# A change to a kernel

A Trainium2 kernel in Tile. Each change is traced through the code before it is run; then its result is given, and at the end why.

## The inputs

From the reference program:

~~~python
D_MODEL = 1024
BATCH = 1
SEQ = 256
DEPTH = 1
CTX_LEN = 256
GRID_W = 64
EPS = 1e-6
ATT_HEADS = 8
ATT_KV_HEADS = 2
ATT_GROUP = ATT_HEADS // ATT_KV_HEADS
HEAD_DIM = 128
ROPE_PAIRS_PER_AXIS = HEAD_DIM // 4
ROPE_THETA = 10000.0
Q_BLOCK = 128
GLA_HEADS = 4
GLA_DK = 64
GLA_DV = 128
GLA_RANK = 16
GLA_TAU = 16.0
GLA_CHUNK = 64
HY_WIDTH = 512
HY_ORDER = 2
HY_BANDS = 16
HY_EMB = 1 + 2 * HY_BANDS
HY_FFN = 64
HY_DECAY_SLOW = -math.log(1e-2) / 1.5
HY_DECAY_FAST = -math.log(1e-2) / 0.3
N_EXPERTS = 16
N_GROUPS = 4
EXPERTS_PER_GROUP = N_EXPERTS // N_GROUPS
TOP_K = 2
D_EXPERT = 512
N_BRANCH = 3
ATT_Q_W = ATT_HEADS * HEAD_DIM
ATT_KV_W = ATT_KV_HEADS * HEAD_DIM
GLA_K_W = GLA_HEADS * GLA_DK
GLA_V_W = GLA_HEADS * GLA_DV
KV_SPLITS = (ATT_KV_W, ATT_KV_W, GLA_K_W, GLA_V_W, 2 * GLA_RANK)
REST_SPLITS = (ATT_Q_W, GLA_K_W, GLA_V_W, 3 * HY_WIDTH, N_BRANCH * D_MODEL)
N_KV_COLS = sum(KV_SPLITS)
N_IN = N_KV_COLS + sum(REST_SPLITS)
DEPTH_2 = 2
PLE_DIM = 256
def setup_inputs(seed=0):
    out = dict(first_inputs(seed))
    for name, value in second_inputs(seed + 1).items():
        if name != "x":
            out[name + "_2"] = value
    return out
def setup_inputs(seed=0):
    import zlib
    import numpy as np
    out = dict(_drawn_inputs(seed))
    spreads = {}
    factors = {'q_norm_g': 8.0,
     'k_norm_g': 8.0,
     'gla_ba': 8.0,
     'gla_norm_g': 5.134,
     'hy_conv_b': 4.454,
     'hy_pos_b1': 8.0,
     'hy_sin_freq': 8.0,
     'hy_pos_b2': 5.719,
     'hy_decay': 2.85,
     'ab_q_norm_2': 8.0,
     'ab_kv_norm_2': 8.0,
     'c_subln_2': 8.0,
     'ffn_conv_b_2': 8.0}
    for name, (base, spread) in spreads.items():
        noise = np.random.default_rng([zlib.crc32(name.encode()), seed]).standard_normal(out[name].shape)
        drawn = base * np.exp(spread * noise) if base else spread * noise
        out[name] = jnp.asarray(drawn.astype(out[name].dtype))
    for name, factor in factors.items():
        out[name] = (out[name] * factor).astype(out[name].dtype)
    return out
~~~

## The kernel

This version passes the check below. Parts that the changes do not touch are left out, as marked.

~~~python
import math
from contextlib import ExitStack
import numpy as np
import concourse.bass as bass
import concourse.tile as tile
from concourse import mybir
F32 = mybir.dt.float32
F32R = mybir.dt.float32r
I32 = mybir.dt.int32
AF = mybir.ActivationFunctionType
OP = mybir.AluOpType
AX = mybir.AxisListType.X
PSUM = bass.MemoryType.PSUM
N = 256
D = 1024
# ... lines 16 to 29 left out
def shape_constants():
# ... lines 31 to 33 left out
    same = (s // 64) == (t // 64)
# ... lines 35 to 49 left out
    one["slots"] = np.tile(np.arange(64)[None, :] / 16, (128, 2))
# ... lines 51 to 86 left out
    lnc = np.where(cnt > 0, np.log(np.maximum(cnt, 1)), -1e30).reshape(2, 128, 256)
    one["lnc"] = lnc.transpose(1, 0, 2).reshape(128, 512)
    cols, groups, at, n = {}, {}, [], 0
    for g, names in CGROUPS.items():
        start = n
        for k in names.split():
            v = np.asarray(one[k], dtype=f32)
            cols[k] = (g, slice(n - start, n - start + v.shape[1]))
            at.append(v)
            n += v.shape[1]
        groups[g] = slice(start, n)
# ... lines 98 to 106 left out
def lay_out(I):
# ... lines 108 to 113 left out
    ak = w_in[:, 0:256].reshape(D, 2, 128)[:, :, eo].reshape(D, 256)
    aq = w_in[:, 1312:2336].reshape(D, 8, 128)[:, :, eo].reshape(D, 1024)
# ... lines 116 to 127 left out
    wg, wu, wd = (I["moe_w_" + k][0] for k in ("gate", "up", "down"))
    out["moe_gu"] = np.concatenate([pack(np.concatenate([wg[e], wu[e]], 1), 2, 1024) for e in range(N_EXP)], 0)
    out["moe_down"] = np.concatenate([pack(wd[e], 2, 1024) for e in range(N_EXP)], 0)
    ab = I["ab_w_in_2"][0]
    out["ab_a"] = pack(ab[:, :1536], 4, 512)
    out["ab_c"] = pack(ab[:, 1536:], 4, 336)
    out["ab_q"] = pack(I["ab_w_q_up_2"][0], 3, 384)
    out["ab_kv"] = pack(I["ab_w_kv_up_2"][0], 2, 1024)
    out["ab_out"] = pack(I["ab_w_out_2"][0], 4, 512)
    out["c_qkv"] = pack(I["c_w_qkv_2"][0], 4, 512)
    out["c_out"] = pack(I["c_w_out_2"][0], 4, 512)
    for i in range(2):
# ... lines 140 to 143 left out
        out[f"ple_proj{i}"] = pack(I["ple_w_proj_2"][i], 2, 1024)
# ... lines 145 to 153 left out
    for i in range(2):
        par[f"fconv_w{i}"] = np.stack([feat(I["ffn_conv_w_2"][i, j]) for j in range(3)], 1).reshape(128, 66)
        par[f"fconv_b{i}"] = feat(I["ffn_conv_b_2"][i])
        for k in ("ln_mix", "ln_ffn"):
# ... lines 158 to 174 left out
    for i in range(2):
        for k in ("ln_mix", "ln_ffn"):
# ... lines 177 to 179 left out
for _i in range(2):
    PAR += [(f"fconv_w{_i}", 66), (f"fconv_b{_i}", 22)]
    for _k in ("ln_mix", "ln_ffn"):
# ... lines 183 to 185 left out
def offsets(spec):
    out, n = {}, 0
    for k, w in spec:
        out[k] = slice(n, n + w)
        n += w
    return out, n
PCOLS, NPAR = offsets(PAR)
ROWS = {"row_a": offsets(ROW_A), "row_b": offsets(ROW_B)}
def stream_order():
    o = []
# ... lines 196 to 203 stand in the diff
    add("w_aq", 0, 4, 4, 512)
    add("w_gkq", 0, 2, 4, 512)
    add("w_gv", 0, 2, 4, 512)
    add("w_ga", 0, 1, 8, 32, "")
    m2 = 0
    for b in range(3):
# ... lines 210 to 221 left out
                add("w_br_gla" if b == 1 else "w_br_hy", j, j + 1, 4, 512, "c")
                add("mod2", m2, m2 + 2, 1, 2048, None)
                m2 += 2
    halves("w_out")
    for e in range(N_EXP + 1):
        if e < N_EXP:
# ... lines 228 to 245 stand in the diff
            if j in range(1, 10):
                add(f"ffn_down{i}", j - 1, j, 2, 1024)
        add(f"ffn_down{i}", 9, 11, 2, 1024)
        add(f"ple_gate{i}", 0, 4, 4, 512)
    return o
BUFS = {"u8": 19, "u4": 8, "u2": 6, "u1": 3, "uh": 4, "us": 7}
# ... lines 252 to 255 left out
class Side:
    def __init__(self):
        self.jobs = []
    def add(self, gen):
        self.jobs.append(gen)
        return gen
    def tick(self, n=1):
        for _ in range(n):
            for g in list(self.jobs):
                if next(g, self) is self:
                    self.jobs.remove(g)
    def finish(self, g):
        while g in self.jobs:
            self.tick()
def program(ctx, tc, A, out, dump=None):
    nc = tc.nc
    dump = dump or (lambda *a: None)
    ctx.enter_context(tc.manual_schedule())
    sb = ctx.enter_context(tc.tile_pool(name="sb", bufs=1))
    pp = ctx.enter_context(tc.tile_pool(name="pp", bufs=8, space=PSUM))
    V, S, G, P = nc.vector, nc.scalar, nc.gpsimd, nc.tensor
    uid = [0]
    def T(shape, name, dt=F32, tag=None):
        n = 4
        for s in shape[1:]:
            n *= s
        if tag is None:
            for t, lim in (("us", 128), ("uh", 512), ("u1", 1024), ("u2", 2048), ("u4", 4096), ("u8", 8192)):
                if n <= lim:
                    tag = t
                    break
        uid[0] += 1
        t = sb.tile(list(shape), dt, tag=tag, bufs=BUFS.get(tag, 1), name=f"{name}{uid[0]}")
        return t
    def T2(shape, name):
        n = 4 * math.prod(shape[1:])
        if n > 4096:
            return T(shape, name + "H", F32R), T(shape, name + "L", F32R)
        t = T([shape[0], 2, *shape[1:]], name, F32R)
        return t[:, 0], t[:, 1]
    def PS(name="ps"):
        uid[0] += 1
        t = pp.tile([128, 512], F32, tag="ps", bufs=8, name=f"{name}{uid[0]}")
        return t
    def mm3(ps, aH, aL, bH, bL, start, stop):
        P.matmul(ps, aH, bH, start=start, stop=False)
        P.matmul(ps, aH, bL, start=False, stop=False)
        P.matmul(ps, aL, bH, start=False, stop=stop)
    def split(h, l, src):
        S.activation(h, src, AF.Copy)
        V.tensor_tensor(l, src, h, op=OP.subtract)
    def bcast(ap, cols):
        return bass.AP(tensor=ap.tensor, offset=ap.offset, ap=[[0, 128], [1, cols]])
    def rsqrt(v, n, tag="us"):
        y = T([128, n], "rs", tag=tag)
# ... lines 311 to 319 left out
    raws, halves = {}, {}
    pos = {"raw": 0, "split": 0, "take": 0}
    def load(depth=None):
        at = order[pieces[min(pos["take"], len(pieces) - 1)][0]][0]
        while pos["raw"] < len(order) and len(raws) < (depth or RAW.get(at, RAW[None])):
# ... lines 325 to 327 left out
            nc.sync.dma_start(t.rearrange("p k c -> p (k c)"), A[name][b])
            raws[i] = t
            pos["raw"] += 1
    def stream():
        load()
        here = pieces[pos["take"]][0]
        while pos["split"] < len(pieces) and len(halves) <= AHEAD.get(order[here][0], AHEAD[None]):
            i, u = pieces[pos["split"]]
# ... lines 336 to 338 left out
            if cut is not None:
# ... lines 340 to 347 left out
                halves[i, u] = T2(list(w.shape), "w")
                split(*halves[i, u], w)
                if u == n - 1:
                    raws.pop(i)
                    load()
            pos["split"] += 1
    def take(name, b, u=0):
        i, v = pieces[pos["take"]]
        assert order[i][:2] == (name, b) and u == v, (order[i], v, name, b, u)
        stream()
        pos["take"] += 1
        return halves.pop((i, u)) if order[i][4] is not None else raws.pop(i)
    side = Side()
    def lin_tok(name, first, nk, xs, mts, cols, evac, tick=0, sub=None, cut=2, hold=0, ready=None):
        ps = {m: PS() for m in mts}
        at, n, kept = 0, nk * cut, []
        def go(m, w, at, last):
            c = sub.get(m, cols) if sub else cols
            kt = w[0].shape[1]
            for k in range(kt):
                h, l = xs(at + k, m)
                mm3(ps[m][:, :c], h, l, w[0][:, k, :c], w[1][:, k, :c], at + k == 0, last and k == kt - 1)
            if last:
                evac(m, ps[m])
        for i in range(n):
            w = take(name, first + i // cut, i % cut)
            if i == 0 and ready:
                ready(mts[0])
            for m in mts[:1] if i < hold else mts:
                go(m, w, at, i == n - 1)
            if i < hold:
                kept.append((w, at))
            at += w[0].shape[1]
            if i == min(hold, n) - 1:
                for m in mts[1:]:
                    if ready:
                        ready(m)
                    for w, a in kept:
                        go(m, w, a, i == n - 1 and a == kept[-1][1])
                kept = []
            if i % cut == cut - 1:
                side.tick(tick)
    def lin_feat(wh, wl, j, x, ps):
        kt = wh.shape[1]
        c = slice(j * 128, j * 128 + 128)
        for k in range(kt):
            h, l = x(k)
            mm3(ps, wh[:, k, c], wl[:, k, c], h, l, k == 0, k == kt - 1)
    def feat_block(name, b, x, per=1):
        for u in range(2):
            wh, wl = take(name, b, u)
            for j in range(per):
                g = u * per + j
                if g % 2 == 0:
                    ps = PS()
                lin_feat(wh, wl, j, x, ps[:, (g % 2) * 256:(g % 2) * 256 + 256])
                if g % 2:
                    yield ps
# ... lines 406 to 433 left out
    ident = C("ident")
# ... lines 435 to 438 left out
    st = {}
# ... lines 440 to 444 left out
        V.tensor_scalar(k, k, magic, None, op0=OP.subtract)
# ... lines 446 to 450 left out
    def hy_filters():
# ... lines 452 to 497 left out
        ab = []
# ... lines 499 to 601 left out
    def by_k(pair):
        return lambda k: (pair[0][:, k], pair[1][:, k])
    def xs_of(pair):
        def f(k, m):
            c = slice(m * 128, m * 128 + 128)
            return pair[0][:, k, c], pair[1][:, k, c]
        return f
# ... lines 609 to 615 left out
    def soft_rows(ps, n, scale, bias_scale):
        mx = T([128, 1], "mx")
        V.tensor_reduce(mx, ps, axis=AX, op=OP.max)
# ... lines 619 to 622 left out
        S.activation(e, ps, AF.Exp, bias=nb, scale=scale, accum_out=sm)
        rs = T([128, 1], "rsum")
        V.reciprocal(rs, sm)
        return e, rs
    def attention():
# ... lines 628 to 660 left out
        vH, vL = T2([128, 4, 256], "v")
# ... lines 662 to 677 left out
        qT = []
# ... lines 679 to 689 left out
        probs, pts = {}, {}
        def scores(u):
# ... lines 692 to 697 left out
            e, rs = soft_rows(ps, 512, sc, sc)
            V.tensor_scalar(e, e, rs, None, op0=OP.mult)
            probs[u] = e
        def turn(u):
# ... lines 702 to 708 left out
            pH, pL = pts[h]
            split(pH[:, :, m], pL[:, :, m], ps.rearrange("p (k t) -> p k t", k=4))
        def weigh(h):
            ps = PS()
            pH, pL = (t.rearrange("p k m t -> p k (m t)") for t in pts.pop(h))
# ... lines 714 to 748 left out
    wh, wl = take("w_ga", 0)
    ps = PS()
# ... lines 751 to 754 left out
    def gla():
# ... lines 756 to 793 left out
        ps = PS()
# ... lines 795 to 819 left out
        def direction(d):
            w, Sf = "fb"[d], states[:, d]
            for i in ((0, 1), (1, 0))[d]:
# ... lines 823 to 827 left out
                qk, ke = T([128, 2, 256], "qk"), T([128, 256], "ke")
# ... lines 829 to 843 left out
                qa = T([128, 4, 512], "gqa", F32R)
# ... lines 845 to 897 left out
        yH, yL = T2([128, 4, 256], "yg")
# ... lines 899 to 926 left out
    def hyena_cols():
        uc = st["uc"] = [T([128, 4, 256], "uc") for _ in range(3)]
        cw = Pc("conv_w").rearrange("p (j c) -> p j c", j=3)
        for b in range(6):
# ... lines 931 to 938 left out
            side.tick()
    def hyena():
        load_consts("fwd", S)
        load_consts("inv", S)
        fH, fL = T2([128, 2, 512], "fwd")
        split(fH, fL, C("fwd").rearrange("p (m f) -> p m f", m=2))
        invH, invL = T2([128, 4, 256], "inv")
        split(invH, invL, C("inv").rearrange("p (k t) -> p k t", k=4))
        zH, zL = T2([128, 2, 512], "z")
        x1 = T([128, 2, 512], "x1t")
        for m in range(2):
            ps = PS()
            for c in range(4):
                P.transpose(ps[:, c * 128:c * 128 + 128], st["uc"][2][:, c, m * 128:m * 128 + 128], ident)
            split(zH[:, m], zL[:, m], ps)
            ps = PS()
            for c in range(4):
                P.transpose(ps[:, c * 128:c * 128 + 128], st["uc"][0][:, c, m * 128:m * 128 + 128], ident)
            S.activation(x1[:, m], ps, AF.Copy)
        yield
        for o in range(2):
            YH, YL = T2([128, 4, 512], "Y")
            sp = st["spec"][o]
            sC, sD = sp[:, 0], sp[:, 1]
            for ft in range(2):
                pr, pi = PS(), PS()
                for ps, b in ((pr, 0), (pi, 256)):
                    for m in range(2):
                        c = slice(b + ft * 128, b + ft * 128 + 128)
                        mm3(ps, fH[:, m, c], fL[:, m, c], zH[:, m], zL[:, m], m == 0, m == 1)
# ... lines 969 to 978 left out
                split(YH[:, ft], YL[:, ft], a)
                split(YH[:, 2 + ft], YL[:, 2 + ft], c)
                yield
            if o == 0:
                zH, zL = T2([128, 2, 512], "z")
                for m in range(2):
                    ps = PS()
                    for k in range(4):
                        c = slice(m * 128, m * 128 + 128)
                        mm3(ps, invH[:, k, c], invL[:, k, c], YH[:, k], YL[:, k], k == 0, k == 3)
                    z = T([128, 512], "zt")
                    V.tensor_tensor(z, ps, x1[:, m], op=OP.mult)
                    split(zH[:, m], zL[:, m], z)
                yield
            else:
                yH, yL = T2([128, 4, 256], "yh")
                st["yhy"] = (yH, yL)
                for c2 in range(2):
                    ps = PS()
                    for a in range(2):
                        c = slice((2 * c2 + a) * 128, (2 * c2 + a) * 128 + 128)
                        for k in range(4):
                            mm3(ps[:, a * 256:a * 256 + 256], YH[:, k, c], YL[:, k, c], invH[:, k], invL[:, k], k == 0, k == 3)
                    y = T([128, 2, 256], "yt")
                    V.tensor_tensor(y, ps.rearrange("p (a t) -> p a t", a=2), st["uc"][1][:, 2 * c2:2 * c2 + 2], op=OP.mult)
                    split(yH[:, 2 * c2:2 * c2 + 2], yL[:, 2 * c2:2 * c2 + 2], y)
        dump("yhyH", yH)
        dump("yhyL", yL)
    side.finish(hyf)
    hyj0 = hyena()
    def start(g, after):
        while after in side.jobs or (g is hyj0 and "uc" not in st):
            yield
        yield from g
    glj = side.add(start(glj, att))
    hyj = side.add(start(hyj0, glj))
    acc2, mod2 = {}, []
    def mod_block(i):
        hf, k = divmod(i, 8)
        w = take("mod2", i)
# ... lines 1019 to 1021 left out
        if k == 7:
            r = T([128, 512], "mrow")
            S.activation(r, acc2.pop(hf), AF.Copy)
# ... lines 1025 to 1029 left out
            for q in range(2):
                t = T([128, D], "mod2")
                for n in range(2):
                    S.activation(t[:, n * 512:n * 512 + 512], ps[2 * q + n], AF.Copy)
                mod2.append(t)
    bm = T([128, 2, 512], "bm")
    for hf in range(2):
        for j in range(4):
            S.dma_start(bm[32 * j:32 * j + 1, hf], A["b_mod2"][:, hf * 2048 + j * 512:hf * 2048 + j * 512 + 512])
    msum = mH = mL = None
    n_mod = 0
    for b, br in ((2, "att"), (1, "gla"), (0, "hy")):
        if br == "gla":
            hyena_cols()
        g = T([128, 8, 256], "gate")
        for j in range(4):
            ps, = feat_block("w_brg", 4 * b + j, by_k(hs[0]))
            S.activation(g[:, 2 * j:2 * j + 2], ps.rearrange("p (a t) -> p a t", a=2), AF.Copy)
# ... lines 1048 to 1050 left out
            side.tick()
# ... lines 1052 to 1054 left out
        side.finish({"att": att, "gla": glj, "hy": hyj}[br])
        y = st["y" + br]
        ys = y.__getitem__ if br == "att" else by_k(y)
        if br == "hy":
            mH, mL = T2([128, 8, 256], "m")
        per = 2 if br == "att" else 4
        for i in range(8 // per):
            for j, ps in enumerate(feat_block("w_br_" + br, i, ys, per // 2)):
                c = slice(per * i + 2 * j, per * i + 2 * j + 2)
# ... lines 1064 to 1067 left out
                if br == "hy":
                    split(mH[:, c], mL[:, c], msum[:, c])
            side.tick()
# ... lines 1071 to 1076 left out
    dump("mH", mH)
    gate1, shift2, scale2, gate2 = mod2
    def lin_sq(name, xs, evac, between=None):
        ps = {(m, n): PS() for m in range(2) for n in range(2)}
        kept = []
        def go(m, n, kk, w):
            for k in range(2):
                h, l = xs(kk + k, m)
                mm3(ps[m, n], h, l, w[0][:, k], w[1][:, k], kk + k == 0, kk + k == 7)
# ... lines 1086 to 1094 stand in the diff
        for w in kept:
            go(1, *w)
        evac(1, [ps[1, n] for n in range(2)])
    load_row("row_b")
    g2n = T([128, D], "g2n")
    S.dma_start(g2n, bcast(A["norm2_g"], D))
    V.scalar_tensor_tensor(scale2, scale2, 1.0, g2n, op0=OP.add, op1=OP.mult)
    x1 = T([128, 2, D], "x1")
    xt = T([128, 2, D], "x")
    S.dma_start(xt, A["x"].rearrange("(m p) d -> p m d", p=128))
    h2H, h2L = T2([128, 2, D], "h2")
    h2T = T([128, 8, 256], "h2T")
    h2s = {}
    def ev_out(m, ps):
        for n in range(2):
            c = slice(n * 512, n * 512 + 512)
# ... lines 1111 to 1113 left out
        j = T([128, D], "junk2")
        S.activation(j, x1[:, m], AF.Square, accum_out=ss)
        V.tensor_scalar(ss, ss, 1 / D, 1e-6, op0=OP.mult, op1=OP.add)
        r = rsqrt(ss, 1)
        h = T([128, D], "h2")
        V.scalar_tensor_tensor(h, x1[:, m], r, scale2, op0=OP.mult, op1=OP.mult)
        V.tensor_tensor(h, h, shift2, op=OP.add)
        h2s[m] = h
    lin_sq("w_out", xs_of((mH, mL)), ev_out)
    load(RAW["moe_gu"])
    dump("x1", x1)
    psr = PS()
    rw = Pc("router_w").rearrange("p (k e) -> p k e", k=8)
    for m in range(2):
        c = slice(m * 128, m * 128 + 128)
        for k4 in range(2):
            ps = PS()
            for k in range(4):
                P.transpose(ps[:, k * 128:k * 128 + 128], h2s[m][:, (4 * k4 + k) * 128:(4 * k4 + k) * 128 + 128], ident)
            S.activation(h2T[:, 4 * k4:4 * k4 + 4, c], ps.rearrange("p (k t) -> p k t", k=4), AF.Copy)
# ... lines 1134 to 1137 left out
        return T(shape, name, tag="us")
    sc = R(E3, "scores")
    S.activation(sc.rearrange("p m e -> p (m e)"), psr[:, :32], AF.Tanh, scale=0.5)
    for m in range(2):
        S.activation(h2H[:, m], h2s[m], AF.Copy)
    V.tensor_scalar(sc, sc, 0.5, 0.5, op0=OP.mult, op1=OP.add)
# ... lines 1144 to 1151 left out
    V.tensor_reduce(gs, pr, axis=AX, op=OP.max)
# ... lines 1153 to 1155 left out
        V.tensor_reduce(mx, v, axis=AX, op=OP.max)
        p = R(shape, "fp")
        V.tensor_tensor(p, v, mx.unsqueeze(2).to_broadcast(shape), op=OP.is_equal)
        V.tensor_tensor(p, p, prio.unsqueeze(1).to_broadcast(shape), op=OP.mult)
        V.tensor_reduce(mx, p, axis=AX, op=OP.max)
        V.tensor_tensor(p, p, mx.unsqueeze(2).to_broadcast(shape), op=OP.is_equal)
# ... lines 1162 to 1166 left out
    V.tensor_tensor(sel, sel, ing, op=OP.mult)
    V.tensor_scalar(ing, ing, big, -big, op0=OP.mult, op1=OP.add)
    V.tensor_tensor(sel, sel, ing, op=OP.add)
# ... lines 1170 to 1173 left out
    V.tensor_tensor(mask, oh1, oh2, op=OP.add)
    V.tensor_tensor(gates, mask, sc, op=OP.mult)
    den = R([128, 2], "den")
    V.tensor_reduce(den, gates, axis=AX, op=OP.add)
    V.reciprocal(den, den)
    V.tensor_tensor(gates, gates, den.unsqueeze(2).to_broadcast(E3), op=OP.mult)
    dump("gates", gates)
    ps = PS()
    P.matmul(ps[:, 0:16], C("up"), mask[:, 0], start=True, stop=True)
    P.matmul(ps[:, 16:32], C("up"), mask[:, 1], start=True, stop=False)
# ... lines 1184 to 1195 left out
    with tc.If(full > CAP):
# ... lines 1197 to 1201 left out
        for e in range(N_EXP):
            def fetch(k, i):
                t = fw[turn[0] % 3]
                turn[0] += 1
                nc.sync.dma_start(t.rearrange("p k c -> p (k c)"), A["moe_" + k][i])
# ... lines 1207 to 1214 left out
            for m in range(2):
# ... lines 1216 to 1219 left out
                for k in range(4):
                    P.transpose(ps[:, k * 128:k * 128 + 128], hf[:, k * 128:k * 128 + 128], ident)
                S.activation(ht, ps, AF.Copy)
            ws = [fetch("down", 2 * e + i) for i in range(2)]
            for n in range(2):
                for m in range(2):
                    ps = fps[m]
                    for k in range(4):
                        P.matmul(ps, hts[m][:, k * 128:k * 128 + 128], ws[k // 2][:, k % 2, n * 512:n * 512 + 512], start=k == 0, stop=k == 3)
# ... lines 1229 to 1232 left out
    V.tensor_scalar(keep, most, float(CAP), None, op0=OP.is_le)
    V.tensor_scalar(gates, gates, keep, None, op0=OP.mult)
    pa = [[PS("pa") for _ in range(2)] for _ in range(2)]
    for m in range(2):
        for n in range(2):
            P.matmul(pa[m][n], ident, x1[:, m, n * 512:n * 512 + 512], start=True, stop=False)
    g2 = T([128, 512], "g2")
    for n in range(2):
        S.activation(g2[n * 64:n * 64 + 64], gate2[n * 64:n * 64 + 64, n * 512:n * 512 + 512], AF.Copy)
    grouped = {}
    def gather(e):
# ... lines 1244 to 1246 left out
                V.tensor_scalar(dp[:, m, a].rearrange("p d s -> p (d s)"), C("slots"), rank[:, m, e + a:e + a + 1],
                                mask[:, m, e + a:e + a + 1], op0=OP.is_equal, op1=OP.mult)
# ... lines 1249 to 1259 left out
        ps = PS()
# ... lines 1261 to 1264 left out
        S.activation(back, ps.rearrange("p (a t) -> p a t", a=2), AF.Copy)
        yield
        ps = PS()
# ... lines 1268 to 1275 left out
    S.dma_start(posi, A["pos"])
# ... lines 1277 to 1279 left out
    for w, n in (("a", 8), ("b", 16)):
# ... lines 1281 to 1287 left out
        V.tensor_scalar(k, k, magic, None, op0=OP.subtract)
# ... lines 1289 to 1291 left out
        c2, s2 = T([128, 2, 2, n], "c2", tag="uh"), T([128, 2, 2, n], "s2", tag="uh")
# ... lines 1293 to 1300 left out
    low, high = slice(0, 64), slice(64, 128)
    def gate_up(e, i, ps):
        w = take("moe_gu", 4 * e + i)
# ... lines 1304 to 1307 left out
        if i == 3:
            t = T([128, 512], "gu")
            S.activation(t, ps, AF.Copy)
            gated[e] = t
    def hidden(e):
        t = gated.pop(e)
        ps = PS()
        for f in range(4):
            P.transpose(ps[:, f * 128:f * 128 + 128], t[:, f * 128:f * 128 + 128], ident)
# ... lines 1317 to 1321 left out
    def down(e):
        hid = hids.pop(e)
        _, back, gsl = grouped.pop(e)
        ps = PS()
        for i in range(2):
            w = take("moe_down", 2 * e + i)
# ... lines 1328 to 1330 left out
        yH, yL = T2([128, 512], "y")
        y = T([128, 512], "y")
        V.scalar_tensor_tensor(y, ps, gsl, g2, op0=OP.mult, op1=OP.mult)
        split(yH, yL, y)
        done[e] = (yH, yL, back)
    def combine(e):
        yH, yL, back = done.pop(e)
        for m in range(2):
            for w, y in enumerate((yH, yL)):
                for n, q in enumerate((low, high)):
                    P.matmul(pa[m][n], back[q, m * 128:m * 128 + 128], y[q], start=False, stop=e == N_EXP - 1 and w == 1)
    side.finish(side.add(gather(0)))
    for e in range(N_EXP + 1):
        if e < N_EXP:
            if e % 2 == 0 and e + 2 < N_EXP:
                nxt = side.add(gather(e + 2))
            ps = PS()
            for i in range(4):
# ... lines 1349 to 1353 left out
                if i > 1:
                    side.tick()
            if e % 2 and e + 1 < N_EXP:
                side.finish(nxt)
# ... lines 1358 to 1363 left out
    x = T([128, 2, D], "x2")
    def sum_x(m):
        for n in range(2):
            c = slice(n * 512, n * 512 + 512)
            if n:
                V.tensor_copy(x[:, m, c], pa[m][n])
            else:
                S.activation(x[:, m, c], pa[m][n], AF.Copy)
    def feat_tile(hl, src, m, nk, affine=None):
        c = slice(m * 128, m * 128 + 128)
        for k4 in range(0, nk, 4):
            w = min(4, nk - k4)
            ps = PS()
            for a in range(w):
                P.transpose(ps[:, a * 128:a * 128 + 128], src[:, m, (k4 + a) * 128:(k4 + a) * 128 + 128], ident)
            v = ps[:, :w * 128].rearrange("p (a t) -> p a t", a=w)
            if affine:
                t = T([128, 4, 128], "aff")
                for a in range(w):
                    k = k4 + a
                    S.activation(t[:, a], v[:, a], AF.Identity, scale=affine[0][:, k:k + 1], bias=affine[1][:, k:k + 1])
                v = t[:, :w]
            split(hl[0][:, k4:k4 + w, c], hl[1][:, k4:k4 + w, c], v)
    def to_feat(src, nk):
        hl = T2([128, nk, 256], "x")
        for m in range(2):
            feat_tile(hl, src, m, nk)
        return hl
    def rope2(v, w, m, nh):
        c2, s2 = rot[w]
        n = c2.shape[3]
        t = T([128, nh, 2, n], "rp", tag="u1")
        v4 = v.rearrange("p h (t n) -> p h t n", t=2)
        for a in range(2):
            V.tensor_tensor(t[:, :, a], v4[:, :, 1 - a], s2[:, m, a].unsqueeze(1).to_broadcast([128, nh, n]), op=OP.mult)
        V.tensor_tensor(v, v, c2[:, m].rearrange("p t n -> p (t n)").unsqueeze(1).to_broadcast([128, nh, 2 * n]), op=OP.mult)
        V.tensor_tensor(v4, v4, t, op=OP.add)
    def soft(ps, scale, add=None):
        p2 = ps.rearrange("p (m t) -> p m t", m=2)
        e = T([128, 2, 256], "pe")
        if add is not None:
            V.scalar_tensor_tensor(e, p2, scale, add, op0=OP.mult, op1=OP.add)
            p2, scale = e, 1.0
        nb, sm = T([128, 2], "nb2"), T([128, 2], "sm2")
        V.tensor_reduce(nb, p2, axis=AX, op=OP.max)
        V.tensor_scalar(nb, nb, -scale, None, op0=OP.mult)
        for m in range(2):
# ... lines 1411 to 1416 stand in the diff
            c = slice(m * 128, m * 128 + 128)
            for a in range(2):
# ... lines 1419 to 1430 stand in the diff
        probs, pts = {}, {}
# ... lines 1432 to 1441 stand in the diff
            for a in range(2):
                pH, pL = pts.pop(2 * p + a)
                for k in range(2):
                    mm3(ps[:, a * 256:a * 256 + 256], vH[:, k, v], vL[:, k, v], pH[:, k], pL[:, k], k == 0, k == 1)
            for a in range(2):
                q = slice(a * 64, a * 64 + 64)
                split(yH[q, base + p], yL[q, base + p], ps[q, a * 256:a * 256 + 256])
        for p in range(6):
            if p < 4:
                scores(p)
            if p > 1:
# ... lines 1453 to 1487 stand in the diff
                j = T([128, 384], "j3")
                S.activation(j[:, :w], lat[:, m, c0:c0 + w], AF.Square, accum_out=ss[:, m:m + 1])
            V.tensor_scalar(ss, ss, 1 / w, 1e-6, op0=OP.mult, op1=OP.add)
            r = rsqrt(ss, 2)
            for m in range(2):
# ... lines 1493 to 1501 stand in the diff
        kb = T([128, 2, 8, 96], "kb")
        vbH, vbL = T2([128, 2, 8, 64], "vb")
        ps = {(m, n): PS() for m in range(2) for n in range(2)}
        for u in range(2):
            wh, wl = take("ab_kv", 0, u)
            for m in range(2):
                h, l = xs_of(ckv)(u, m)
                for n in range(2):
                    mm3(ps[m, n], h, l, wh[:, 0, n * 512:n * 512 + 512], wl[:, 0, n * 512:n * 512 + 512], u == 0, u == 1)
        for m in range(2):
            for n in range(2):
                p3 = ps[m, n].rearrange("p (h d) -> p h d", h=4)
                S.activation(kb[:, m, 4 * n:4 * n + 4, :64], p3[:, :, :64], AF.Copy)
                split(vbH[:, m, 4 * n:4 * n + 4], vbL[:, m, 4 * n:4 * n + 4], p3[:, :, 64:])
            V.tensor_copy(kb[:, m, :, 64:], lat[:, m, 640:].unsqueeze(1).to_broadcast([128, 8, 32]))
            rope2(qb[:, m].rearrange("p (h d) -> p h d", h=8)[:, :, 64:], "b", m, 8)
        side.tick()
        bT = []
        for t in (qb.rearrange("p m (h d) -> p m h d", h=8), kb):
            h_, l_ = T2([96, 8, 256], "bT")
            for h in range(0, 8, 2):
                ps = PS()
                for a in range(2):
# ... lines 1525 to 1538 stand in the diff
        lp = T([128, 256], "lamv")
        S.dma_start(lp, bcast(A["lam"], 256))
        lp = lp.rearrange("p (a b d) -> p a b d", a=2, b=2)
        V.tensor_tensor(pr, lp[:, :, 0], lp[:, :, 1], op=OP.mult)
        l2 = T([128, 2], "lam2")
        V.tensor_reduce(l2, pr, axis=AX, op=OP.add)
        S.activation(l2, l2, AF.Exp)
# ... lines 1546 to 1548 left out
        yH, yL = T2([128, 8, 256], "yc")
        def attention(hf, qT, kT, vH, vL):
            probs, pts = {}, {}
            def get(j):
                h, q = j // 2, slice((j % 2) * 64, (j % 2) * 64 + 64)
                return qT[0][q, h], qT[1][q, h], kT[0][q, h], kT[1][q, h]
            def scores(h):
                es = []
                for a, ps in enumerate(score_pair(get, h)):
                    e, rs = soft(ps, 0.125)
                    if a:
                        V.tensor_tensor(rs, rs, lam.to_broadcast([128, 2]), op=OP.mult)
                    es.append((e, rs))
# ... lines 1562 to 1565 left out
                probs[h] = e0
            po = []
            def weigh(h):
                if not po:
                    po.extend((PS("oc0"), PS("oc1")))
                pH, pL = pts.pop(h)
                v = slice(h * 128, h * 128 + 128)
                for m in range(2):
                    c = slice(m * 128, m * 128 + 128)
                    for k in range(2):
                        mm3(po[m][:, v], pH[:, k, c], pL[:, k, c], vH[:, k, v], vL[:, k, v], k == 0, k == 1)
            for h in range(6):
# ... lines 1578 to 1581 left out
                if 0 < h < 5:
                    pts[h - 1] = turn_head(probs.pop(h - 1))
# ... lines 1584 to 1597 left out
            for k2 in range(2):
                ps = PS()
                for a in range(2):
                    for m in range(2):
                        P.transpose(ps[:, a * 256 + m * 128:a * 256 + m * 128 + 128], o[:, m, (2 * k2 + a) * 128:(2 * k2 + a) * 128 + 128], ident)
                k = 4 * hf + 2 * k2
                split(yH[:, k:k + 2], yL[:, k:k + 2], ps.rearrange("p (a t) -> p a t", a=2))
        jobs = []
        for n in range(2):
            q, k = T([128, 2, 512], "qc"), T([128, 2, 512], "kc")
            for w, t in ((0, q), (1, k)):
                lin_tok("c_qkv", 4 * w + 2 * n, 2, xs, range(2), 512, lambda m, ps: S.activation(t[:, m], ps, AF.Copy), tick=1)
                for m in range(2):
                    rope2(t[:, m].rearrange("p (h d) -> p h d", h=8)[:, :, :16], "a", m, 8)
            vH, vL = T2([128, 2, 512], "vc")
            lin_tok("c_qkv", 8 + 2 * n, 2, xs, range(2), 512, lambda m, ps: split(vH[:, m], vL[:, m], ps), tick=1)
            if n:
                side.finish(jobs[0])
# ... lines 1616 to 1622 stand in the diff
        for n in range(2):
            V.bn_stats(bs[:, n], v[:, m, n * 512:n * 512 + 512])
        mv = T([128, 2], "mv")
        V.bn_aggr(mv, bs)
        w = T([128, 1], "var")
        V.tensor_scalar(w, mv[:, 1:2], 1e-5, None, op0=OP.add)
        r = rsqrt(w, 1)
        V.tensor_scalar(v[:, m], v[:, m], mv[:, 0:1], r, op0=OP.subtract, op1=OP.mult)
    def layer(x, kind, i, run):
        v = T([128, 2, D], "v")
        def evac(m, ps):
            for n in range(2):
                c = slice(n * 512, n * 512 + 512)
                V.scalar_tensor_tensor(v[:, m, c], x[:, m, c], ALPHA, ps[n], op0=OP.mult, op1=OP.add)
            norm_rows(v, m)
        run(evac)
        gb = T([128, 2, D], "gb")
        S.dma_start(gb.rearrange("p a d -> p (a d)"), bcast(A[f"{kind}_gb{i}"], 2 * D))
# ... lines 1641 to 1652 stand in the diff
        hid, ws = {}, {}
        def down(j, m, k):
            hH, hL = hid[j]
            if (j, k) not in ws:
                ws[j, k] = take(f"ffn_down{i}", j, k)
            wh, wl = ws[j, k]
            c = slice(m * 128, m * 128 + 128)
            for n in range(2):
                v = slice(n * 512, n * 512 + 512)
                mm3(pd[m][n], hH[:, k, c], hL[:, k, c], wh[:, 0, v], wl[:, 0, v], j == 0 and k == 0, j == 10 and k == 1)
# ... lines 1663 to 1669 stand in the diff
                S.activation(d, u, AF.Identity, bias=fb[:, q:q + 1], scale=fw[:, 1, q:q + 1])
                V.scalar_tensor_tensor(d[:, 1:], u[:, :255], fw[:, 0, q:q + 1], d[:, 1:], op0=OP.mult, op1=OP.add)
                V.scalar_tensor_tensor(d[:, :255], u[:, 1:], fw[:, 2, q:q + 1], d[:, :255], op0=OP.mult, op1=OP.add)
            S.activation(c, c, AF.Gelu_apprx_tanh)
            V.tensor_tensor(c, c, pq[1].rearrange("p (a t) -> p a t", a=2), op=OP.mult)
            hid[j] = T2([128, 2, 256], "fh")
            split(*hid[j], c)
            if 0 < j < 10:
                for k in range(2):
                    for m in range(2):
                        down(j - 1, m, k)
        for j, m, k in ((9, 0, 0), (9, 0, 1), (9, 1, 0), (10, 0, 0), (10, 0, 1), (9, 1, 1), (10, 1, 0), (10, 1, 1)):
# ... lines 1682 to 1716 stand in the diff
            S.activation(s, ps, AF.Sigmoid)
            V.tensor_tensor(s, s, pq[:, m, c], op=OP.mult)
            V.tensor_tensor(x[:, m, c], x[:, m, c], s, op=OP.add)
            if i == 1:
                nc.sync.dma_start(out[0, m * 128:m * 128 + 128, c], x[:, m, c])
        for n in range(2):
            lin_tok(f"ple_gate{i}", 2 * n, 2, xs_of(xf), range(2), 512, lambda m, ps: evac(m, n, ps),
                    hold=0 if n else 4, ready=None if n else ready)
        dump(f"xp{i}", x)
# ... lines 1726 to 1729 left out
def build(nc, arrays, dump_outs=None):
    A = {k: nc.dram_tensor("in_" + k, a.shape, mybir.dt.from_np(a.dtype), kind="ExternalInput").ap() for k, a in arrays.items()}
    out = nc.dram_tensor("out_0_dram", (1, N, D), F32, kind="ExternalOutput").ap()
    with tile.TileContext(nc) as tc, ExitStack() as ctx:
        program(ctx, tc, A, out, dump_outs(nc) if dump_outs else None)
# ... lines 1735 to 1742 left out
~~~

## The check

Each version is built for the chip and then run in the instruction-level simulator with its race detector on. The run must end, and the outputs must be finite and agree with the reference within bounds. A version can fail by a data race, a semaphore race, a deadlock, NaN or inf, wrong values, a read of memory that it has not written, or a refusal by the build. The simulator fills memory that was never written with NaN and refuses most reads of bytes that still belong to an earlier tile. Tile gives a tile its slot at its first write; tiles of one tag take their slots in the order in which the code first writes them, while other ready work may be reordered; a deadlock over slots is found when the kernel is built.

## Change 1, to the kernel above

~~~diff
--- before.py
+++ after.py
@@ -196,8 +196,10 @@
     def add(name, lo, hi, kt, cols, cut="k"):
         for i in range(lo, hi):
             o.append((name, i, kt, cols, cut))
-    def halves(name):
+    def halves(name, layer=None):
         for i in (0, 2, 1, 3):
+            if i == 1 and layer is not None:
+                add(f"ple_proj{layer}", 0, 1, 2, 1024)
             add(name, i, i + 1, 4, 512)
     add("mod1", 0, 8, 1, 2048, None)
     add("w_kv", 0, 2, 4, 512)
@@ -228,18 +230,17 @@
             add("moe_gu", 4 * e, 4 * e + 4, 2, 1024, None)
         if e:
             add("moe_down", 2 * e - 2, 2 * e, 2, 1024, None)
+    add("ab_c", 0, 4, 4, 336)
     add("ab_a", 0, 6, 4, 512)
-    add("ab_c", 0, 4, 4, 336)
     add("ab_q", 0, 2, 3, 384, "3")
     add("ab_kv", 0, 1, 2, 1024)
-    halves("ab_out")
+    halves("ab_out", 0)
     for i in range(2):
         if i:
             for n in range(2):
                 for w in range(3):
                     add("c_qkv", 4 * w + 2 * n, 4 * w + 2 * n + 2, 4, 512)
-            halves("c_out")
-        add(f"ple_proj{i}", 0, 1, 2, 1024)
+            halves("c_out", 1)
         for j in range(11):
             add(f"ffn_gate{i}", j, j + 1, 8, 256, "c")
             add(f"ffn_up{i}", j, j + 1, 8, 256, "c")
@@ -1086,9 +1087,13 @@
         for kh in range(2):
             for n in range(2):
                 for u in range(2):
-                    kept.append((n, kh * 4 + u * 2, take(name, 2 * n + kh, u)))
-                    go(0, *kept[-1])
-                side.tick()
+                    w = (n, kh * 4 + u * 2, take(name, 2 * n + kh, u))
+                    go(0, *w)
+                    if kh:
+                        kept.append(w)
+                    else:
+                        go(1, *w)
+                    side.tick()
             if kh == 0 and between:
                 between()
         evac(0, [ps[0, n] for n in range(2)])
@@ -1411,6 +1416,10 @@
             S.activation(e[:, m], p2[:, m], AF.Exp, bias=nb[:, m:m + 1], scale=scale, accum_out=sm[:, m:m + 1])
         V.reciprocal(sm, sm)
         return e, sm
+    def diagonal(r):
+        d = T([128, 128], "diag", tag="u1")
+        S.activation(d, ident, AF.Copy, scale=r)
+        return d
     def score_pair(get, p):
         banks = [PS(), PS()]
         for m in range(2):
@@ -1419,12 +1428,17 @@
                 qh, ql, kh, kl = get(2 * p + a)
                 mm3(banks[a][:, m * 256:m * 256 + 256], qh[:, c], ql[:, c], kh, kl, True, True)
         return banks
-    def turn_head(e):
+    def turn_head(e, rs=None):
         h, l = T2([128, 2, 256], "pp")
         ps = PS()
         for m in range(2):
+            d = diagonal(rs[:, m:m + 1]) if rs is not None else None
             for k in range(2):
-                P.transpose(ps[:, (k * 2 + m) * 128:(k * 2 + m) * 128 + 128], e[:, m, k * 128:k * 128 + 128], ident)
+                o, i = ps[:, (k * 2 + m) * 128:(k * 2 + m) * 128 + 128], e[:, m, k * 128:k * 128 + 128]
+                if rs is None:
+                    P.transpose(o, i, ident)
+                else:
+                    P.matmul(o, i, d, start=True, stop=True)
         split(h, l, ps.rearrange("p (k t) -> p k t", k=2))
         return h, l
     def pair_attention(get, scale, add, vH, vL, y, base):
@@ -1432,10 +1446,7 @@
         yH, yL = y
         def scores(p):
             for a, ps in enumerate(score_pair(get, p)):
-                e, rs = soft(ps, scale, add)
-                for m in range(2):
-                    V.tensor_scalar(e[:, m], e[:, m], rs[:, m:m + 1], None, op0=OP.mult)
-                probs[2 * p + a] = e
+                probs[2 * p + a] = soft(ps, scale, add)
         def weigh(p):
             ps = PS()
             v = slice(p * 128, p * 128 + 128)
@@ -1453,35 +1464,41 @@
                 weigh(p - 2)
             if 0 < p < 5:
                 for a in range(2):
-                    pts[2 * p - 2 + a] = turn_head(probs.pop(2 * p - 2 + a))
+                    pts[2 * p - 2 + a] = turn_head(*probs.pop(2 * p - 2 + a))
             yield
+    def load_p(i):
+        pt = T([128, 2, 256], "pt")
+        S.dma_start(pt, A[f"p{i}"].rearrange("(k p) t -> p k t", p=128))
+        hl = T2([128, 2, 256], "p")
+        split(*hl, pt)
+        return hl
+    def ple_proj(i, p):
+        o = T([128, 2, D], "pq")
+        ws = [take(f"ple_proj{i}", 0, k) for k in range(2)]
+        for m in range(2):
+            for n in range(2):
+                ps = PS("pq")
+                for k in range(2):
+                    h, l = xs_of(p)(k, m)
+                    c = slice(n * 512, n * 512 + 512)
+                    mm3(ps, h, l, ws[k][0][:, 0, c], ws[k][1][:, 0, c], k == 0, k == 1)
+                S.activation(o[:, m, n * 512:n * 512 + 512], ps, AF.Copy)
+                side.tick()
+        return o
     def mixer_ab(x, evac):
         load_consts("win", S)
+        p = load_p(0)
         lnc = C("lnc").rearrange("p (m t) -> p m t", m=2)
         xf = T2([128, 8, 256], "x")
         xs = xs_of(xf)
-        qk = [T([128, 2, 512], "qa"), T([128, 2, 512], "ka")]
         def ready(m):
             sum_x(m)
             feat_tile(xf, x, m, 8)
+        lat = T([128, 2, 672], "lat")
         for n in range(2):
-            lin_tok("ab_a", 2 * n, 2, xs, range(2), 512, lambda m, ps: S.activation(qk[n][:, m], ps, AF.Copy),
+            lin_tok("ab_c", 2 * n, 2, xs, range(2), 336, lambda m, ps: S.activation(lat[:, m, n * 336:n * 336 + 336], ps[:, :336], AF.Copy),
                     hold=0 if n else 4, ready=None if n else ready)
         dump("x2", x)
-        vH, vL = T2([128, 2, 512], "va")
-        for m in range(2):
-            for t in qk:
-                rope2(t[:, m].rearrange("p (h d) -> p h d", h=8)[:, :, :16], "a", m, 8)
-        lin_tok("ab_a", 4, 2, xs, range(2), 512, lambda m, ps: split(vH[:, m], vL[:, m], ps))
-        qT, kT = (to_feat(t, 4) for t in qk)
-        y = T2([128, 8, 256], "ab")
-        def get_a(h):
-            q = slice((h % 2) * 64, (h % 2) * 64 + 64)
-            return qT[0][q, h // 2], qT[1][q, h // 2], kT[0][q, h // 2], kT[1][q, h // 2]
-        ja = side.add(pair_attention(get_a, 0.125, lnc, vH, vL, y, 0))
-        lat = T([128, 2, 672], "lat")
-        for n in range(2):
-            lin_tok("ab_c", 2 * n, 2, xs, range(2), 336, lambda m, ps: S.activation(lat[:, m, n * 336:n * 336 + 336], ps[:, :336], AF.Copy), tick=1)
         for c0, w, g in ((0, 384, "ab_q_g"), (384, 256, "ab_kv_g")):
             ss = T([128, 2], "ss3")
             for m in range(2):
@@ -1493,9 +1510,25 @@
                 V.scalar_tensor_tensor(lat[:, m, c0:c0 + w], lat[:, m, c0:c0 + w], r[:, m:m + 1], Rc(g), op0=OP.mult, op1=OP.mult)
         for m in range(2):
             rope2(lat[:, m, 640:].unsqueeze(1), "b", m, 1)
+        qk = [T([128, 2, 512], "qa"), T([128, 2, 512], "ka")]
+        def ev_qk(n, m, ps):
+            S.activation(qk[n][:, m], ps, AF.Copy)
+            rope2(qk[n][:, m].rearrange("p (h d) -> p h d", h=8)[:, :, :16], "a", m, 8)
+        vH, vL = T2([128, 2, 512], "va")
+        for n in range(3):
+            lin_tok("ab_a", 2 * n, 2, xs, range(2), 512, (lambda m, ps: ev_qk(n, m, ps)) if n < 2 else lambda m, ps: split(vH[:, m], vL[:, m], ps))
+            if n == 0:
+                cq = to_feat(lat, 3)
+                ckv = to_feat(lat[:, :, 384:], 2)
+            else:
+                t = to_feat(qk[n - 1], 4)
+                qT, kT = (t, None) if n == 1 else (qT, t)
+        y = T2([128, 8, 256], "ab")
+        def get_a(h):
+            q = slice((h % 2) * 64, (h % 2) * 64 + 64)
+            return qT[0][q, h // 2], qT[1][q, h // 2], kT[0][q, h // 2], kT[1][q, h // 2]
+        ja = side.add(pair_attention(get_a, 0.125, lnc, vH, vL, y, 0))
         side.tick()
-        cq = to_feat(lat, 3)
-        ckv = to_feat(lat[:, :, 384:], 2)
         qb = T([128, 2, 768], "qb")
         for n in range(2):
             lin_tok("ab_q", n, 1, xs_of(cq), range(2), 384, lambda m, ps: S.activation(qb[:, m, n * 384:n * 384 + 384], ps[:, :384], AF.Copy), tick=1, cut=3)
@@ -1525,14 +1558,20 @@
                     for m in range(2):
                         P.transpose(ps[:96, a * 256 + m * 128:a * 256 + m * 128 + 128], t[:, m, h + a], ident)
                 split(h_[:, h:h + 2], l_[:, h:h + 2], ps[:96].rearrange("p (a t) -> p a t", a=2))
+                if h % 4:
+                    side.tick()
             bT += [h_, l_]
-            side.tick()
         f = "p m h d -> p m (h d)"
         jb = side.add(pair_attention(lambda h: [t[:, h] for t in bT], 96 ** -0.5, None, vbH.rearrange(f), vbL.rearrange(f), y, 4))
+        side.tick()
         side.finish(ja)
-        lin_sq("ab_out", xs_of(y), evac, between=lambda: side.finish(jb))
+        def between():
+            st["pq"] = ple_proj(0, p)
+            side.finish(jb)
+        lin_sq("ab_out", xs_of(y), evac, between=between)
         dump("abH", y[0])
     def mixer_c(x, evac):
+        p = load_p(1)
         xs = xs_of(to_feat(x, 8))
         lam = T([128, 1], "lam")
         pr = T([128, 2, 64], "lamp")
@@ -1616,7 +1655,10 @@
             qT, kT = to_feat(q, 4), to_feat(k, 4)
             jobs.append(side.add(attention(n, qT, kT, vH, vL)))
         side.finish(jobs[0])
-        lin_sq("c_out", xs_of((yH, yL)), evac, between=lambda: side.finish(jobs[1]))
+        def between():
+            st["pq"] = ple_proj(1, p)
+            side.finish(jobs[1])
+        lin_sq("c_out", xs_of((yH, yL)), evac, between=between)
         dump("ycH", yH)
     def norm_rows(v, m):
         bs = T([128, 2, 6], "bs")
@@ -1641,12 +1683,11 @@
         f = T2([128, 8, 256], "x")
         def feats(m):
             feat_tile(f, v, m, 8, (Pc(f"{kind}_g{i}"), Pc(f"{kind}_b{i}")))
-        def rest():
-            for m in range(2):
-                V.tensor_tensor(v[:, m], v[:, m], gb[:, 0], op=OP.mult)
-                V.tensor_tensor(v[:, m], v[:, m], gb[:, 1], op=OP.add)
+        def rest(m):
+            V.tensor_tensor(v[:, m], v[:, m], gb[:, 0], op=OP.mult)
+            V.tensor_tensor(v[:, m], v[:, m], gb[:, 1], op=OP.add)
         return v, f, feats, rest
-    def ffn(i, xf, evac):
+    def ffn(i, xf, evac, ready):
         pd = [[PS("pd") for _ in range(2)] for _ in range(2)]
         fw = Pc(f"fconv_w{i}").rearrange("p (j c) -> p j c", j=3)
         fb = Pc(f"fconv_b{i}")
@@ -1663,7 +1704,18 @@
             if m:
                 ws.pop((j, k))
         for j in range(11):
-            pq = [ps for w in ("gate", "up") for ps in feat_block(f"ffn_{w}{i}", j, by_k(xf))]
+            if j:
+                pq = [ps for w in ("gate", "up") for ps in feat_block(f"ffn_{w}{i}", j, by_k(xf))]
+            else:
+                pq, kept = [PS(), PS()], []
+                for m in range(2):
+                    ready(m)
+                    c = slice(m * 128, m * 128 + 128)
+                    for g in range(4):
+                        if m == 0:
+                            kept.append(take(f"ffn_{('gate', 'up')[g // 2]}{i}", 0, g % 2))
+                        lin_feat(*kept[g], 0, lambda k: (xf[0][:, k, c], xf[1][:, k, c]),
+                                 pq[g // 2][:, (g % 2) * 256 + m * 128:(g % 2) * 256 + m * 128 + 128])
             c = T([128, 2, 256], "fc")
             for a in range(2):
                 u, d, q = pq[0][:, a * 256:a * 256 + 256], c[:, a], 2 * j + a
@@ -1682,35 +1734,16 @@
             down(j, m, k)
             if (j, k) == (10, 1):
                 evac(m, pd[m])
-    def ple_proj(i):
-        pH, pL = T2([128, 2, 256], "p")
-        pt = T([128, 2, 256], "pt")
-        S.dma_start(pt, A[f"p{i}"].rearrange("(k p) t -> p k t", p=128))
-        split(pH, pL, pt)
-        o = T([128, 2, D], "pq")
-        ps = {(m, n): PS("pq") for n in range(2) for m in range(2)}
-        for k in range(2):
-            wh, wl = take(f"ple_proj{i}", 0, k)
-            for m in range(2):
-                h, l = xs_of((pH, pL))(k, m)
-                for n in range(2):
-                    mm3(ps[m, n], h, l, wh[:, 0, n * 512:n * 512 + 512], wl[:, 0, n * 512:n * 512 + 512], k == 0, k == 1)
-        for m in range(2):
-            for n in range(2):
-                S.activation(o[:, m, n * 512:n * 512 + 512], ps[m, n], AF.Copy)
-        return o
     for i in range(2):
         x, xf, feats, rest = layer(x, "ln_mix", i, lambda evac: (mixer_c if i else mixer_ab)(x, evac))
-        feats(0)
-        pq = ple_proj(i)
-        feats(1)
-        rest()
-        dump(f"xa{i}", x)
-        x, xf, feats, rest = layer(x, "ln_ffn", i, lambda evac: ffn(i, xf, evac))
+        pq = st.pop("pq")
         def ready(m):
             feats(m)
-            if m:
-                rest()
+            rest(m)
+        x, xf, feats, rest = layer(x, "ln_ffn", i, lambda evac: ffn(i, xf, evac, ready))
+        def ready(m):
+            feats(m)
+            rest(m)
         def evac(m, n, ps):
             c = slice(n * 512, n * 512 + 512)
             s = T([128, 512], "sig")
~~~

### Trace

1. The hunks, in order.
- `halves(name, layer)`: inserts `ple_proj{layer}` block 0 before block 1; stream order only.
- Order list: `ab_c` moves before `ab_a`; `ple_proj` moves inside `halves("ab_out")` and `halves("c_out")`.
- `lin_sq`: m=1 runs at once for kh=0, only kh=1 weights are kept, a tick follows every piece; four "ps" banks.
- `diagonal`: new [128,128] tile, tag u1 (3 slots), ScalarE Copy with pointer scale.
- `turn_head`: fp32 matmul against `d` replaces the transpose when `rs` is given.
- `scores`: keeps `(e, sm)`; `sm` is 8 bytes, tag us (7 slots), and lives longer.
- `load_p`, `ple_proj`: `pt` u2, `p` pair u4, `pq` u8; one PS at a time. `mixer_ab` does `lat` first.
- `qk`, `va`, `cq`, `ckv`, `qT`, `kT` reordered.
- `bT` ticks moved; `between` adds `ple_proj`; `mixer_c` gets `load_p(1)`.
- `mixer_c` `between` likewise.
- `rest(m)` per tile; `ffn` takes `ready`.
- `ffn` j=0: token-split matmuls into two banks.
- Old `ple_proj` removed; `ready` closure passed into `ffn`.

2. Do takes match the order? Order: ab_c 0-3, ab_a 0-5, ab_q, ab_kv, ab_out 0, 2, ple_proj0, ab_out 1, 3. `lin_sq` takes `2 * n + kh`: kh=0 gives 0, 2; `between` takes ple pieces 0, 1; kh=1 gives 1, 3. `w_out` has `layer=None` and no `between`. In `ffn` j=0, g=0..3 takes gate u0, u1, up u0, u1, as `feat_block` did. The `take` assert holds throughout.

3. Does `lin_sq` read unwritten `y`? kh=0 covers kk = 0, 2, so k-tiles 0..3, written by `ja` (base 0), finished before the call. kh=1 reads 4..7 after `side.finish(jb)`. In `mixer_c`, `jobs[0]` writes k = 0..3 and is finished first. For m=1, start falls at kh=0, u=0, and stop at kk+k = 7 in the kept loop; each (m, n) owns its bank. Both groups accumulate eight k-tiles once.

4. Is the diagonal product right? `matmul(o, i, d)` gives o[key, t'] = Σ_t e[t, key]·d[t, t'] = e[t', key]·rs[t'], the scaled transpose. `d` = ident × per-partition `rs[:, m]`, with `sm` inverted in `soft`. Both operands are F32 in SBUF, as in the router's `P.matmul(..., C("up"), mask...)`, output 128 columns. Four `start=True, stop=True` matmuls share a bank at columns 0, 256, 128, 384; the Trainium skill, "PSUM — Partial Sum Buffer", states that a first matmul clears bits and not data, so finished blocks survive. `mixer_c` calls `turn_head(probs.pop(h - 1))` on a bare `e0`, keeping the transpose. The Trainium skill, "ScalarE: Activation LUTs", allows scale as a [128,1] pointer operand for ACTIVATE; it notes special operand handling for Copy without saying what, so legality rests on the general rule.

5. Does the longer life of `sm` deadlock tag us? Each trip writes nb, sm, nb, sm. `sm` of trip p is read by `diagonal` in trip p+1, after `scores(p+1)` has written four more. One job at trip p+1: live are sm0, sm1 (trip p), then nb0', sm0', nb1', sm1'. Each nb dies at its Exp, so the peak is 5. Two jobs together would add two held `sm` tiles: 7, the limit. Ticks after `ja` is added: 1 (`side.tick()`), 2 (two `ab_q` calls, cut=3, one tick each), 1 after `ab_kv`, then `h % 4` at h = 2, 6 for two tensors: 4. The fourth tick is trip p=3, the fifth p=4 turns the last probs, the seventh ends `ja`. `jb` therefore starts alone. The `rsqrt` calls on `lat` now precede `ja`, and `norm_rows` follows `finish(jb)`. Slots come from a free pool at first write, so 5 of 7 suffices.

6. Tag u1 has 3 slots: `diag` and `rp`. Each `diag` is read by two matmuls emitted directly after it, and each `rp` dies inside `rope2`. Every slot wait points to earlier code. Other u1 tiles held across this region would be in lines left out.

7. PSUM count. During `lin_sq`, four banks are held. A `jb` trip takes 2 score banks, 1 in `weigh`, 2 in `turn_head`, each evacuated in the trip; `ple_proj` evacuates its bank before `side.tick()`. In `mixer_c`, `po` holds two more: 4 + 2 + 2 = 8 at `scores`, both released by `soft`, and `ple_proj` needs 4 + 2 + 1. At the start of `mixer_ab`, `pa` holds 4; `ready(0)` frees two, then `feat_tile` and `ps[0]` fit. `ffn` j=0: two `pq` plus transposes; `pd` is first written at j=1.

8. Tag u4, 8 slots, in `mixer_ab`. Held: `row_b` (3136 bytes), `p`, `qa`, `cq`H/L (3072 bytes each, T2 splits only above 4096, so one tile of 6144: u8), `ckv` (pair 4096: u4), `ka`. That is 5; `va`, `qT`, `kT` pairs are 8192, u8. During attention, apart from `row_b`: `p`, `ckv`, up to four `pp` (turned at p+1, weighed at p+2 before the new turn, so in fact two live plus releases): at most 6. Weight halves of [128,2,512] pair to u8; `ab_c` halves 5376, u8.

9. Tag u8, 19 slots. During `ja`: x, xf (2, dead after ab_a), lat, cq, va, qT, kT, y (2), qb, kb, vb, bT (3072 ×... [96,8,256] is 8192: four tiles), plus `v` unwritten yet. lat, cq, xf, qT and kT die before `bT`, va and qb before its second pair; live then are x, y2, kb, vb, bT4 = 9 plus weights in flight. In `lin_sq` the kept set falls from 8 to 4 while `pq` adds 1 and ple weights 2 briefly. `RAW` and `AHEAD` values are left out, so the total cannot be closed exactly; the peak in `lin_sq` drops.

10. `ffn` j=0 layout. Cut "c" gives [128,8,128] pieces; output columns (g%2)·256 + m·128 in bank g//2, matching `pq[0][:, a*256:...]`. Each group's 24 matmuls run start to stop consecutively, so later starts clear only bits. `xf[:, k, c]` for tile m is written by `ready(m)` just before. Four kept pairs of 8192 bytes live for both m.

11. Closure binding. The first `ready` reads `feats` and `rest` at call time, inside `layer(...)` before its tuple is assigned, so they are the ln_mix versions, and `xf` likewise. `rest(m)` changes `v[:, m]` after `feats(m)` read it; Tile orders that write after the transposes. The ffn `evac` reads `x[:, m]` after both `rest` calls. `pq` in the loop is popped from `st` and is distinct from `ffn`'s local. In `mixer_ab`, `lat` is normalised and roped before `to_feat` at n=0; `qk[n-1]` is roped in `ev_qk` before its `to_feat`; the lambdas run within their own n.

12. Weighing. No fault follows from the printed lines. The riskiest new access is the late read `S.activation(d, ident, AF.Copy, scale=r)` of `sm`, closed by `ja` having turned its last probs before `jb = side.add(...)`, leaving 5 of 7 slots. Residual risks are the u8 count under unseen prefetch depths and Copy with a pointer scale. The forecast is a pass.

Verdict before the run: it passes the check (chance of passing: 69 in 100).

### Result

The version passed the check.

## Why change 1 passed

A near version deadlocked:

~~~text
DeadlockException: Deadlock detected!
Tile diag1111_7909 (needed by I-7910, InstActivation from kernel.py::1421) is waiting for a slot of tag 'uh' of pool 'sb' (bufs=4); all of that tag's slots are held by c2725_5845, c2729_5863, s2726_5846, s2730_5864.
If the tiles on a line above must be live at the same time, raise bufs= for their tag or give some of them another tag.
  line 1773, in kernel: build(nc, arrays)
  line 1766, in build: with tile.TileContext(nc) as tc, ExitStack() as ctx:
~~~

From that version to this one:

~~~diff
--- before.py
+++ after.py
@@ -1418,5 +1418,5 @@
         return e, sm
     def diagonal(r):
-        d = T([128, 128], "diag", tag="uh")
+        d = T([128, 128], "diag", tag="u1")
         S.activation(d, ident, AF.Copy, scale=r)
         return d
~~~

The change adds a tile class, `diag`, and lengthens the life of `sm`. The weakest point is the slot that `diag` needs. A [128,128] fp32 tile is 512 bytes per partition, which `T` would file under "uh", with `BUFS` of 4. The rotary tables `c2, s2 = T([128, 2, 2, n], "c2", tag="uh"), ...` are made twice, for "a" and "b", so they fill all four slots. `rope2(..., "a", ...)` in `mixer_c` reads them after both `pair_attention` jobs, and the "b" pair is still read by `rope2(qb..., "b", m, 8)` in `mixer_ab`, which is emitted after the first `diagonal` of `ja`.

The near version used `tag="uh"`. Its message says `diag1111_7909` waits on 'uh', held by two `c2` and two `s2` tiles. The deciding rule is the builder's and the message states it: tiles live together must fit in the tag's `bufs`. That deadlock is found while building, so no program reaches a chip.

`tag="u1"` avoids it. The u1 users printed in `mixer_ab`, `rp` and `diag`, are read only by instructions emitted right after their write: `rp` inside `rope2`, `d` by two matmuls. No printed u1 tile is held across the attention, so 3 slots rotate. The pass covers the simulator only; the pointer-scaled Copy on a chip is not run.

The trace in hindsight. Step 6 decided it: `diag` and `rp` die at once in u1. It never noted that the default tag "uh" is full.

Step 5 holds on a recount. "the peak is 5": with one nb dead before the next, the peak is sm0, sm1, sm0', nb1', sm1', which is 5 only at the last write; that stands. "`jb` therefore starts alone" is right: eight ticks precede `jb`, and `ja` yields six times, so the seventh removes it. Step 7's "two `pq` plus transposes" holds.

Three steps slip without changing the verdict. Step 4 credits the note on Copy's operand handling to the wrong page; it stands in the Trainium skill, "ScalarE activation tables: per-element evaluation and per-set limits". Step 6 lists only `diag` and `rp` under u1, but `ke` and `lamv`, 1024 bytes each, fall there by size; neither is live during `pair_attention`. Step 8's "at most 6" leaves out the `ab_q` weight pieces: a block of 3 by 384 taken in three pieces gives pairs of 3072 bytes, which is u4.

Steps 6, 8 and 9 rested on left-out lines (`RAW`, `AHEAD`, other u1 tiles). The result settles the u8 count and that the build accepts Copy with a pointer scale.

To carry over. When a change adds a scratch tile to a pool whose tags are chosen by size, list the long-lived tiles already under that tag and check that a slot stays free at the new tile's first write.
